# A change to a kernel

A Trainium2 kernel in raw Bass. Each change is traced through the code before it is run; then its result is given, and at the end why.

## The inputs

From the reference program:

~~~python
D_MODEL = 1024
BATCH = 1
SEQ = 256
DEPTH = 2
DA_HEADS = 4
DA_HEAD_DIM = 64
DA_QK_WIDTH = DA_HEADS * 2 * DA_HEAD_DIM
DA_WIDTH = DA_HEADS * 2 * DA_HEAD_DIM
MLA_HEADS = 8
MLA_Q_RANK = 256
MLA_KV_RANK = 128
MLA_NOPE = 64
MLA_ROPE = 32
MLA_V = 64
MLA_QK = MLA_NOPE + MLA_ROPE
MLA_WIDTH = MLA_HEADS * MLA_V
SSM_D_INNER = D_MODEL
SSM_HEAD_DIM = 64
SSM_HEADS = SSM_D_INNER // SSM_HEAD_DIM
SSM_GROUPS = 4
SSM_STATE = 128
SSM_CONV = 4
SSM_CHUNK = 128
SSM_CONV_DIM = SSM_D_INNER + 2 * SSM_GROUPS * SSM_STATE
FFN_DIM = 2816
FFN_CONV = 3
REL_BUCKETS = 32
REL_MAX_DIST = 128
ROPE_THETA = 10000.0
Q_BLOCK = 128
EPS = 1e-6
_IN_SIZES = (DA_QK_WIDTH, DA_QK_WIDTH, DA_WIDTH, MLA_Q_RANK, MLA_KV_RANK, MLA_ROPE,
             SSM_D_INNER, SSM_CONV_DIM, SSM_HEADS, 3 * D_MODEL)
IN_COLS = sum(_IN_SIZES)
_IN_OFFSETS = tuple(int(v) for v in np.cumsum(_IN_SIZES)[:-1])
f32 = jnp.float32
MEM_LEN = 256
HEAD_DIM = 64
N_CONV_GROUPS = 6
CONV_WIDTH = 31
N_Q_HEADS = 6
def setup_inputs(seed=0):
    out = dict(first_inputs(seed))
    for name, value in second_inputs(seed + 1).items():
        if name != "x":
            out[name + "_2"] = value
    return out
def setup_inputs(seed=0):
    import zlib
    import numpy as np
    out = dict(_drawn_inputs(seed))
    spreads = {}
    factors = {'norm_mix': 3.55,
     'norm_ffn': 2.746,
     'da_q_norm': 8.0,
     'da_k_norm': 8.0,
     'da_subln': 7.075,
     'mla_q_a_norm': 8.0,
     'mla_kv_a_norm': 8.0,
     'mla_q_norm': 8.0,
     'mla_k_norm': 8.0,
     'ssm_conv_b': 4.984,
     'ssm_d': 3.295,
     'ssm_norm': 5.755,
     'ffn_conv_b': 3.103,
     'ffn1_norm_2': 5.519,
     'mix_norm_2': 4.972,
     'conv_b_2': 3.063,
     'conv_ln_g_2': 5.706,
     'conv_ln_b_2': 6.28,
     'swa_q_norm_2': 8.0,
     'swa_k_norm_2': 8.0,
     'swa_sinks_2': 36.6,
     'mem_norm_2': 8.0,
     'mem_q_norm_2': 8.0,
     'mem_k_norm_2': 8.0,
     'ffn2_norm_2': 6.052}
    for name, (base, spread) in spreads.items():
        noise = np.random.default_rng([zlib.crc32(name.encode()), seed]).standard_normal(out[name].shape)
        drawn = base * np.exp(spread * noise) if base else spread * noise
        out[name] = __import__('jax').numpy.asarray(drawn.astype(out[name].dtype))
    for name, factor in factors.items():
        out[name] = (out[name] * factor).astype(out[name].dtype)
    return out
~~~

## The kernel

This version passes the check below. Parts that the changes do not touch are left out, as marked.

~~~python
from contextlib import ExitStack
import numpy as np
import concourse.bass as bass
from concourse import mybir
F32 = mybir.dt.float32
I32 = mybir.dt.int32
F32R = mybir.dt.float32r
ALU = mybir.AluOpType
ACT = mybir.ActivationFunctionType
AX = mybir.AxisListType.X
P = 128
T = 256
NC = T // P
D = 1024
KD = D // P
LAYERS = 2
# ... lines 17 to 20 left out
RING = 4
# ... lines 22 to 24 left out
def proj(kind, *js):
    return [("proj", kind, j) for j in js]
def attention(units, at):
    steps = []
# ... lines 29 to 40 left out
def spread(projs, norms, ropes=(), delay=3):
    after = [[] for _ in projs]
    last = {key: projs.index(("proj", *of)) for key, of in norms}
    for key, _ in norms:
        after[last[key]] += [("sq", *key)]
        after[last[key] + 1] += [("sum", *key), ("rs", *key)]
    for key, rope in ropes:
        after[min(last[key] + delay, len(projs) - 1)] += [("rope", *rope)]
    return [s for p, more in zip(projs, after) for s in [p] + more]
# ... lines 50 to 58 left out
XBC_EARLY = 2
FILL_AT = (1, 1, 2, 1, 1, 1, 1, 2, 1, 1, 2, 1, 1, 1, 1, 3, 0, 0)
GATES_AT = (2, 1, 1, 0, 1, 0, 2, 1, 1, 0, 1, 0, 2, 1, 1, 1, 1, 0, 0)
Z = deal(proj("z", *range(8)), Z_AT)
MLA = [s for n in range(4) for s in proj("uq", 2 * n, 2 * n + 1) + Z[2 * n]
       + proj("uk", 2 * n, 2 * n + 1) + (proj("va", 2 + n) if n < 2 else proj("uv", 2 * n - 4, 2 * n - 3))
       + Z[2 * n + 1]]
AT1 = deal(proj("xbc", *range(XBC_EARLY, 16)) + proj("gate", *range(8)), FILL_AT)
for u, n in ((7, 0), (11, 1)):
    AT1[u] = [("sq", "sub", n)] + AT1[u]
    AT1[u + 1] = AT1[u + 1] + [("sum", "sub", n), ("rs", "sub", n)]
def ada(pair, *ks):
    return [("ada", pair, k) for k in ks]
def steps1a(layer):
    early = proj("cq", 0, 1) + proj("ckv", 0) + proj("krdt", 0) + proj("qk", *range(8)) + proj("va", 0, 1)
    steps = spread(early + MLA + proj("xbc", *range(XBC_EARLY)),
# ... lines 75 to 79 left out
    pairs = ["m1", "m2"] + (["n0"] if layer + 1 < LAYERS else [])
    chunks = [c for pair in pairs for c in [ada(pair, k) for k in range(KD)]]
    chunks = [c + ([("adat", c[0][1], 0)] if c[0][2] == KD - 1 else []) for c in chunks]
    total = sum(WIDTH.get(s[1], 8) for s in steps if s[0] == "proj")
    out, t, given = [], 0, 0
    for s in steps:
        out.append(s)
        if s[0] == "proj":
            t += WIDTH.get(s[1], 8)
# ... lines 89 to 93 left out
    if layer == 0:
        made = [("bias", "", b) for b in range(1, BUCKETS)]
        now, out = made[:BIAS_EARLY], out
        rest, mixed, n = made[BIAS_EARLY:], [], 0
        for s in out:
            mixed.append(s)
            if s[0] in ("proj", "ada"):
                n += 1
                if n > 6 and n % 2 == 0 and rest:
                    mixed.append(rest.pop(0))
# ... lines 104 to 107 left out
    return (out + [("pad", "", 4), ("vt", "va", 0), ("vt", "va", 1), ("vt", "vb", 0), ("vt", "vb", 1)]
# ... lines 109 to 111 left out
GATES = deal(proj("gate", *range(8, 24)), GATES_AT)
BRANCH_A = [[("branch", "brA", k) for k in range(4 * n, 4 * n + 4)] for n in range(2)]
STEPS1B = ([("silu", "", 0)] + GATES[0] + [("dt", "", 0)]
# ... lines 115 to 117 left out
           + [s for j in range(8) for s in ([("decay", "", j + 1)] if j < 7 else [])
              + ([("sum", "ssm", j // 2 - 1), ("rs", "ssm", j // 2 - 1)] if j % 2 == 0 and j else [])
              + GATES[11 + j] + (BRANCH_A[j - 6] if j > 5 else [])
              + [("y", "", j)] + ([("gates", "", 0)] if j == 5 else [])
              + ([("sq", "ssm", j // 2)] if j % 2 else [])]
           + [("branch", "brB", 0), ("branch", "brB", 1), ("sum", "ssm", 3), ("rs", "ssm", 3), ("gates", "", 1)]
           + [("branch", "brB", j) for j in range(2, 8)]
           + [("branch", b, j) for b in ("brC", "out") for j in range(8)])
WIDTH = {"uq": 2, "uk": 1, "uv": 1, "brA": 4, "brB": 4, "m0": 16, "m1": 16, "m2": 16, "n0": 16}
# ... lines 127 to 139 stand in the diff
def ranges(blocks, first_tile):
    at, t = {}, first_tile
    for kind, j, n in blocks:
        at[kind, j] = (t, t + n)
# ... lines 144 to 146 left out
    marks, before = {}, first_tile
    real = [b for b in blocks if b[0] != ""]
    for kind, j, n in real:
        t1 = tiles[kind, j][1] if (kind, j, n) != real[-1] else end
        marks[kind, j] = (t1, t1 - before)
        before = t1
# ... lines 153 to 155 left out
def numbered(steps, *wanted):
    return {s: i for i, s in enumerate(s for s in steps if s[0] in wanted)}
class Plan1:
    def __init__(self, layer):
        self.a = steps1a(layer)
        order = self.a + STEPS1B
        self.mix = [(kind, j, j if step == "pad" else WIDTH.get(kind, 8)) for step, kind, j in order
                    if step in ("proj", "branch", "pad", "ada")]
# ... lines 164 to 166 left out
        self.a_slots = max(self.tiles[kind, j][1] for step, kind, j in self.a if step in ("proj", "ada")) // TPS + RING
        self.nseq = {s[1:]: i for s, i in numbered(order, "sq").items()}
        self.rseq = {s[1:]: i for s, i in numbered(order, "rope").items()}
        self.aseq = {s[1]: i for s, i in numbered(order, "adat").items()}
        turns = [s for s in order if s[0] in ("adat", "vt", "xt") or s == ("dt", "", 1)
                 or s[0] == "turn" and head_of(s[2]) is not None]
        self.tseq = {s: i for i, s in enumerate(turns)}
PLANS = [Plan1(l) for l in range(LAYERS)]
# ... lines 175 to 179 left out
BASE1 = [sum(PLANS[i].slots + NJ for i in range(l)) for l in range(LAYERS + 1)]
BASE2 = [BASE1[LAYERS] + l * SLOTS2 for l in range(LAYERS + 1)]
# ... lines 182 to 191 left out
PAR2, NPAR2 = columns(("ffn1_norm", 8), ("mix_norm", 8), ("conv_w", 93), ("conv_b", 3), ("ln_g", 3),
# ... lines 193 to 197 left out
def build(nc, A, out):
    ctx = ExitStack()
    with ctx:
        def sb(name, shape, dt=F32):
            return ctx.enter_context(nc.sbuf_tensor(name, shape, dt))
        bank = [ctx.enter_context(nc.psum_tensor(f"bank{i}", [P, 512], F32)) for i in range(8)]
        ring = sb("ring", [P, RING, SLOT])
        con = sb("con", [P, NCON])
        pars = [sb(f"par{i}", [P, NPARMAX]) for i in range(2)]
        par = pars[0]
        x = sb("x", [P, KD, T])
# ... lines 209 to 222 stand in the diff
            phases["n"] += 1
            work["W"] = phase.enter_context(nc.sbuf_tensor(f"work{phases['n']}", [P, 119 * 256], F32))
            return phase
        phases = {"n": 0}
        used = {"at": 0}
        def cut(n, shape=None):
            a = used["at"]
            used["at"] += n
            assert used["at"] <= 119 * 256, used["at"]
            v = work["W"][:, a:a + n]
            if shape is None:
                return v
            if len(shape) == 2:
                return v.rearrange("p (a b) -> p a b", a=shape[0])
            return v.rearrange("p (a b c) -> p a b c", a=shape[0], b=shape[1])
        sems = {}
        scope = [ctx]
        def S(name):
            if name not in sems:
                sems[name] = scope[-1].enter_context(nc.semaphore(name))
            return sems[name]
# ... lines 244 to 246 left out
        def open_scope():
            scope.append(ExitStack())
        def close_scope():
            for name in [n for n in sems if n not in lasting]:
                del sems[name]
            scope.pop().close()
        def C(name, n=1, k=0, parts=slice(0, P)):
            return con[parts, CON[name] + k:CON[name] + k + n]
        class Engine:
            def __init__(self, eng, name):
                self.e, self.sem, self.name = eng, S(name + "_chain"), name
            def link(self, ins):
                chain[self.name] = chain.get(self.name, 0) + 1
                ins.then_inc(self.sem, 1)
                self.e.wait_ge(self.sem, chain[self.name])
        chain = {}
        def clear_all():
            with nc.Block() as block:
                @block.sync
                def _(sp):
                    for name, s in sems.items():
                        if name not in lasting:
                            sp.sem_clear(s)
# ... lines 270 to 281 left out
        def fetch(sp, g):
            sp.dma_start(ring[:, g % RING, :], A["w"][g]).then_inc(full[g % RING], 16)
        def stream_loop(sp, first, last, sem, value, step, also=None):
            rounds = (last - first) // RING
            with sp.Fori(0, rounds) as i:
                for u in range(RING):
                    sp.wait_ge(sem, i * (RING * step) + (value + u * step))
                    if also is not None:
                        sp.wait_ge(also, i * (RING * step) + (value + u * step))
                    sp.dma_start(ring[:, (first + u) % RING, :], A["w"][bass.ds(i * RING + (first + u), 1)]
                                 ).then_inc(full[(first + u) % RING], 16)
            for g in range(first + rounds * RING, last):
                sp.wait_ge(sem, value + (g - first) * step)
                if also is not None:
                    sp.wait_ge(also, value + (g - first) * step)
# ... lines 297 to 315 left out
        def norm_rs_of(act, a, tag, ps, rs):
            a.link(act.activation(rs[:, :], ps[:, 0:T], ACT.Ln, bias=eps[:, :], scale=1.0 / D))
            act.activation(rs[:, :], rs[:, :], ACT.Exp, scale=-0.5).then_inc(S(tag + "_rs"), 1)
        def refine(dve, v, ps, rs, spare, width, read, count):
            dve.scalar_tensor_tensor(spare, ps, width * EPS, rs, ALU.add, ALU.mult).then_inc(read, 1)
# ... lines 321 to 399 left out
        def ffn_act(act, a, tag, base, conv):
            def one(j, n, w, peel=False, full_n=None):
# ... lines 402 to 412 left out
                if conv:
                    for half in range(2):
                        act.activation(cv[:, j % 2, half, :], up_out(j, half, conv), ACT.Identity,
                                       scale=w(half * 4 + 2), bias=w(half * 4 + 3)).then_inc(S(tag + "_part"), 1)
# ... lines 417 to 490 left out
        def ffn(tag, base, conv, weight, shift, finish, more, load=None):
# ... lines 492 to 494 left out
            def buf(name, shape, dt=F32):
                return phase.enter_context(nc.sbuf_tensor(f"ffn{phases['n']}_{name}", shape, dt))
# ... lines 497 to 500 left out
            with phase, nc.Block() as block:
# ... lines 502 to 513 left out
                def _(act):
# ... lines 515 to 518 left out
                    for j in range(KD):
                        act.wait_ge(ready, j + 1)
                        if shift is not None:
                            act.activation(h[:, j, :], h[:, j, :], ACT.Identity,
                                           bias=shift(j)).then_inc(S(tag + "_h"), 1)
# ... lines 524 to 573 left out
        def mixer1(layer):
# ... lines 575 to 597 left out
            qb, kb = cut(8 * T, (8, T)), cut(8 * T, (8, T))
# ... lines 599 to 629 left out
            def norm_rs_act(act, a, key):
# ... lines 631 to 636 left out
                a.link(act.activation(rsb[parts, n % 2, 0:w_], bank[2][parts, 0:w_], ACT.Ln,
                                      bias=eps[parts, :], scale=1.0 / width))
# ... lines 639 to 662 left out
            def first_half():
                with nc.Block() as block:
                    @block.sync
                    def _(sp):
                        if layer == 0:
                            sp.dma_start(c_raw, A["c"]).then_inc(S("c_in"), 16)
                            sp.dma_start(x[:, :, :], A["x"]).then_inc(S("x_in"), 16)
                            for n, name in enumerate(("pos1", "pos2")):
                                sp.dma_start(pos_i[:, n, :].bitcast(I32), A[name]).then_inc(S("pos_in"), 16)
                            sp.dma_start(pcol_i.bitcast(I32), A["pos1c"]).then_inc(S("pos_in"), 16)
                            sp.dma_start(relb, A["rel"]).then_inc(S("pos_in"), 16)
                            fetch(sp, 0)
                            sp.dma_start(con[:, :], A["con"]).then_inc(S("con_in"), 16)
                            fetch(sp, 1)
                            fetch(sp, 2)
                            for n in range(2):
                                sp.dma_start(pars[n][:, 0:NPAR1], A["par1"][n]).then_inc(S("params_in"), 16)
# ... lines 680 to 690 left out
                    def _(act):
                        a = Engine(act, "act")
                        if layer == 0:
# ... lines 694 to 696 left out
                            act.activation(cact[:, :, 0], c_sig, ACT.Copy).then_inc(S("cact_ready"), 1)
# ... lines 698 to 701 left out
                    def _(pool):
                        if layer == 0:
                            pool.memset(ones[:, :], 1.0).then_inc(S("pool_set"), 1)
                            pool.memset(eps[:, :], EPS).then_inc(S("pool_set"), 1)
                            pool.memset(cact[:, :, :], 0.0).then_inc(S("pool_set"), 1)
# ... lines 707 to 712 left out
            def start_act(act, a):
# ... lines 714 to 719 left out
                for j in range(KD):
                    act.wait_ge(S("m_scaled"), j + 1)
                    act.activation(h[:, j, :], h[:, j, :], ACT.Identity, bias=mod[:, j:j + 1]).then_inc(S("m_h"), 1)
# ... lines 723 to 770 left out
            def bias_dve(dve, b):
# ... lines 772 to 774 left out
                for hd in range(4):
                    dve.wait_ge(S("bias_steps"), 4 * (b - 1) + hd + 1)
                    dve.scalar_tensor_tensor(bias[:, hd, :], hot, reld[:, 4 * b + hd:4 * b + hd + 1],
                                             bias[:, hd, :], ALU.mult, ALU.add).then_inc(S("bias_steps"), 1)
# ... lines 779 to 803 left out
            def steps_pe(pe, steps):
                for step, kind, j in steps:
# ... lines 806 to 818 left out
                    elif step in ("proj", "branch"):
                        t0, t1 = TILES1[kind, j]
                        if step == "proj":
                            i = pj_index[kind, j]
                            if i >= 2:
                                pe.wait_ge(S("pj_free"), i - 1)
                        else:
                            n = br_index[kind, j]
                            i = n + len(pj_index)
                            if n < 2:
                                pe.wait_ge(S("pj_free"), len(pj_index))
# ... lines 830 to 842 left out
                        elif kind in ("uk", "uv"):
                            if (kind, j) == ("uk", 0):
                                norm_ready(pe, ("ckv", 0))
                                pe.wait_ge(S("pj_free"), pj_index["krdt", 0] + 1)
# ... lines 847 to 882 left out
                    elif step == "vt":
                        i = TSEQ[step, kind, j]
                        pe.wait_ge(S("pj_free"), 1 + (pj_index["va", 3] if kind == "va" else pj_index["uv", 3]))
# ... lines 886 to 915 left out
                    elif step == "values" and head_of(j) is not None:
# ... lines 917 to 924 left out
                        if n < 4:
                            out_rows, v_ = slice(0, P), [vat[:, c, n * P:n * P + P] for c in range(2)]
                        else:
                            out_rows = slice(64 * (n % 2), 64 * (n % 2) + 64)
                            v_ = [vbt[:, c, (n - 4) * 64:(n - 4) * 64 + 64] for c in range(2)]
# ... lines 930 to 992 left out
            def steps_act(act, a, steps):
                for step, kind, j in steps:
# ... lines 995 to 1004 left out
                    elif step == "proj":
# ... lines 1006 to 1014 left out
                        act.activation(dst[0:m_rows, :], bank[i % 2][0:m_rows, 0:T], ACT.Copy).then_inc(S("pj_free"), 1)
                    elif step == "sq":
                        blocks = {"q": [("qk", 2 * j + 1)], "k": [("qk", 2 * j + 5)], "cq": [("cq", 1)],
                                  "ckv": [("ckv", 0)], "mq": [("uq", 2 * j + 1)], "mk": [("uk", 2 * j + 1)]}
                        if kind in blocks:
                            act.wait_ge(S("pj_free"), pj_index[blocks[kind][0]] + 1)
# ... lines 1021 to 1032 left out
                    elif step == "scores":
                        act.wait_ge(S("max_ready"), j + 1)
                        for c, cols in enumerate((slice(0, 128), slice(128, 384))):
                            ins = act.activation(probs[:, j % 3, cols], probs[:, j % 3, cols], ACT.Exp,
                                                 bias=nm[:, j % 2, c:c + 1], accum_out=sm[:, j % 2, c:c + 1])
# ... lines 1038 to 1051 left out
                    elif step == "silu":
                        for n in range(8):
                            v_ = flat(xc[:, 2 * n:2 * n + 2, :])
                            act.activation(v_, v_, ACT.Silu).then_inc(S("xc_silu"), 1)
                        for n in range(4):
                            v_ = flat(z[:, 2 * n:2 * n + 2, :])
                            act.activation(v_, v_, ACT.Silu).then_inc(S("z_silu"), 1)
                        act.preload_act_table_set("natural_log_exp_and_others")
                    elif step == "gates":
                        for n in range(8) if j == 0 else range(8, 12):
                            v_ = flat(gates[:, 2 * n:2 * n + 2, :])
                            act.wait_ge(S("pj_free"), pj_index["gate", 2 * n + 1] + 1)
                            act.activation(v_, v_, ACT.Sigmoid).then_inc(S("gate_sig"), 1)
                        if j == 0:
                            act.preload_act_table_set("natural_log_exp_and_others")
                    elif step == "dt" and j == 0:
# ... lines 1068 to 1070 left out
                        act.activation(dtt[HR, :], dtt[HR, :], ACT.Ln, bias=ones[HR, 0:1]).then_inc(S("dt_ln"), 1)
                        act.wait_ge(S("cs_ready"), 1)
                        act.activation(wend[HR, 0:P], cs[HR, 0:P], ACT.Exp, scale=-1.0,
                                       bias=cs[HR, P - 1:P]).then_inc(S("w_exp"), 1)
# ... lines 1075 to 1087 left out
                    elif step == "decay":
                        act.wait_ge(S("seg_ready"), j + 1)
                        v_ = seg[:, j % 2, :, :].rearrange("p a t -> p (a t)")
                        act.activation(v_, v_, ACT.Exp).then_inc(S("seg_exp"), 1)
# ... lines 1092 to 1096 left out
            def steps_dve(dve, v, steps):
                for step, kind, j in steps:
# ... lines 1099 to 1121 left out
                    elif step == "proj" and kind == "xbc":
                        dve.wait_ge(S("pj_free"), pj_index[kind, j] + 1)
# ... lines 1124 to 1202 left out
                    elif step == "decay":
# ... lines 1204 to 1216 left out
                        for hh in range(2):
                            for c in range(2):
                                r = 2 * j + hh
                                v_ = seg[:, j % 2, hh, c * P:c * P + P]
# ... lines 1221 to 1249 left out
            HR = slice(32, 48)
# ... lines 1251 to 1257 left out
            with nc.Block() as block:
                @block.sync
                def _(sp):
                    stream_loop(sp, base + plan.a_slots, base + plan.slots + RING, S("tiles_used"),
# ... lines 1262 to 1290 left out
                            pool.tensor_tensor(merged[:, j, :], merged[:, j, :], tmp[:, i % 2, :],
                                               ALU.add).then_inc(S("merged"), 1)
                @block.vector
                def _(dve):
                    steps_dve(dve, Engine(dve, "dve"), STEPS1B)
# ... lines 1296 to 1302 stand in the diff
            sqb, rsb = cut(1024, (2, 512)), cut(1024, (2, 512))
            ropet = cut(512)
            probs, pt = cut(1536, (3, 512)), cut(1024, (2, 512))
            nm, sm, rc = cut(4, (2, 2)), cut(4, (2, 2)), cut(4, (2, 2))
            nsink, sinkx = cut(6), cut(4, (2, 2))
            TAPS = 31
# ... lines 1309 to 1315 stand in the diff
            NORM = {"mk": (mk, ["mkn", "mkn"]), "qa": (qk[:, 0:2, :], ["qn", "qn"]),
                    "qb": (qk[:, 2:4, :], ["qn", "kn"]), "qm": (qm, ["mqn", "mqn"])}
            rseq = {s[2]: i for i, s in enumerate([s for s in STEPS2 if s[0] == "rope"])}
            nseq = {s[1]: i for i, s in enumerate([s for s in STEPS2 if s[0] == "sq"])}
            tseq = {s: i for i, s in enumerate([s for s in STEPS2 if s[0] in ("vt", "turn")])}
            pj = {(k, j): i for i, (k, j) in enumerate((k, j) for st, k, j in STEPS2 if st == "proj")}
            base, seen = BASE2[layer], set()
            def flat(ap):
                return ap.rearrange("p a t -> p (a t)") if len(ap.shape) == 3 else ap
            def unit(u):
                return ("swa", u // 2, u % 2) if u < 6 else ("mem", (u - 6) // 2, u % 2)
            def parts_of(u):
                return ((0, 128), (128, 384)) if u < 6 else ((0, 256), (256, 512))
# ... lines 1329 to 1335 stand in the diff
                    norm_pe(pe, "mm", bank[2], memh)
                    for step, kind, j in STEPS2:
                        if step == "proj":
                            i = pj[kind, j]
                            t0, t1 = TILES2[kind, j]
                            if i >= 2:
                                pe.wait_ge(S("pj_free"), i - 1)
                            need(pe, seen, base, t0, t1)
                            src = {"mk": memh, "mv": memh, "out": y}.get(kind, h)
# ... lines 1345 to 1351 stand in the diff
                                    pe.wait_ge(S("ov_free"), 5)
                                m = pe.matmul(bank[i % 2][:, 0:T], tile(t0 + k, base), src[:, k, :], start=k == 0,
                                              stop=k == KD - 1)
                            m.then_inc(S("tiles_used"), USED2[kind, j][1])
                            if kind == "out" and j >= 2:
                                next_sum(pe, "o", j - 2)
                        elif step == "sum":
# ... lines 1359 to 1366 left out
                        elif step == "rope":
                            pe.wait_ge(S("norm_done"), nseq[("qa", "qb")[j]] + 1)
# ... lines 1369 to 1372 left out
                        elif step == "vt":
                            i = tseq[step, kind, j]
                            pe.wait_ge(S("pj_free"), pj[("mv", 1) if kind == "mv" else ("v", 0)] + 1)
                            if i:
                                pe.wait_ge(S("tp_free"), i)
                            for b_ in range(2 if kind == "mv" else 1):
                                src = mvf[:, b_, :] if kind == "mv" else vf
                                m = pe.transpose(bank[5][:, b_ * P:b_ * P + P], src[:, j * P:j * P + P], C("ident", P))
                            m.then_inc(S("tp_ready"), 1)
                        elif step == "scores":
# ... lines 1383 to 1391 left out
                            q_, k_ = (qk[rows_, b_, :], qk[rows_, 3, :]) if what == "swa" else \
                                     (qm[rows_, b_, :], mk[rows_, b_, :])
# ... lines 1394 to 1405 left out
                        elif step == "values":
# ... lines 1407 to 1415 left out
                            if what == "swa":
                                v_ = [vt[:, c, 64 * half:64 * half + 64] for c in range(2)]
                                second = slice(P, T)
                            else:
                                v_ = [mvt[:, c, b_ * P + 64 * half:b_ * P + 64 * half + 64] for c in range(2)]
                                second = slice(0, T)
                            pe.matmul(ov[out_rows, 0:T], v_[0], pt[:, j % 2, 0:T], start=True, stop=False,
                                      skip_group_check=True)
                            pe.matmul(ov[out_rows, second], v_[1], pt[:, j % 2, T:T + second.stop - second.start],
# ... lines 1425 to 1432 stand in the diff
                                pe.wait_ge(S("ln_squares"), 1)
                                src, ps = sig, bank[1]
                            for b_ in range(3):
                                m = pe.matmul(ps[:, 0:T], ones[:, :], src[:, b_, :], start=b_ == 0, stop=b_ == 2)
                            m.then_inc(S("ln_sums"), 1)
                    for j in range(KD - 2, KD):
                        next_sum(pe, "o", j)
                    pe.wait_ge(S("o_next_sum"), KD)
                @block.scalar
                def _(act):
# ... lines 1443 to 1449 stand in the diff
                            i = pj[kind, j]
                            act.wait_ge(S("tiles_used"), USED2[kind, j][0])
                            dst = {"mk": lambda: mk[:, j, :], "mv": lambda: mvf[:, j, :],
                                   "ca": lambda: glu[:, j, TAPS - 1:TAPS - 1 + T], "cg": lambda: sig[:, j, :],
                                   "q": lambda: qk[:, j, :], "k": lambda: qk[:, 3, :], "v": lambda: vf,
                                   "qm": lambda: qm[:, j, :]}[kind]()
                            func = ACT.Sigmoid if kind == "cg" else ACT.Copy
                            act.activation(dst, bank[i % 2][:, 0:T], func).then_inc(S("pj_free"), 1)
                            if (kind, j) == ("cg", 2):
                                act.preload_act_table_set("natural_log_exp_and_others")
                        elif step == "sq":
                            n = nseq[kind]
                            act.wait_ge(S("pj_free"), pj[{"mk": ("mk", 1), "qa": ("q", 1), "qb": ("q", 2),
                                                          "qm": ("qm", 1)}[kind]] + 1)
# ... lines 1464 to 1466 left out
                        elif step == "rs":
# ... lines 1468 to 1471 left out
                            a.link(act.activation(rsb[:, n % 2, :], bank[2][:, :], ACT.Ln, bias=eps[:, :],
# ... lines 1473 to 1475 left out
                        elif step == "vt":
                            act.wait_ge(S("tp_ready"), tseq[step, kind, j] + 1)
                            dst, w_ = (mvt[:, j, :], T) if kind == "mv" else (vt[:, j, :], P)
                            act.activation(dst, bank[5][:, 0:w_], ACT.Copy).then_inc(S("tp_free"), 1)
                        elif step == "scores":
# ... lines 1481 to 1483 left out
                            for c, (c0, c1) in enumerate(parts_of(j)):
                                ins = act.activation(probs[:, j % 3, c0:c1], probs[:, j % 3, c0:c1], ACT.Exp,
                                                     bias=nm[:, j % 2, c:c + 1], accum_out=sm[:, j % 2, c:c + 1])
# ... lines 1487 to 1497 left out
                        elif step == "ln" and j == 1:
                            act.wait_ge(S("ln_centred"), 3)
                            act.activation(flat(sig[:, :, :]), flat(cvo[:, :, :]), ACT.Square).then_inc(S("ln_squares"), 1)
                            act.wait_ge(S("ln_sums"), 2)
                            a.link(act.activation(rs_m, bank[1][:, 0:T], ACT.Ln, bias=eps[:, :], scale=1.0 / 384))
                            act.activation(rs_m, rs_m, ACT.Exp, scale=-0.5).then_inc(S("ln_rs"), 1)
                        elif step == "ln" and j == 2:
                            for b_ in range(3):
                                act.wait_ge(S("ln_scaled"), b_ + 1)
                                act.activation(y[:, b_, :], cvo[:, b_, :], ACT.Silu,
                                               bias=p2("ln_b", b_)).then_inc(S("conv_out"), 1)
                    next_squares(act, "o", lambda j: (S("pj_free"), pj["out", j] + 1))
# ... lines 1510 to 1532 stand in the diff
                    v.link(dve.tensor_scalar(nsink, p2("sinks", 0, 6), -1.0, None, ALU.mult))
                    norm_dve(dve, v, "mx", sum_bank, x, lambda j: p2("mix_norm", j), h, "_h")
                    norm_dve(dve, v, "mm", bank[2], mem, lambda j: p2("mem_norm", j), memh, "_h", memh, rs_m)
                    for step, kind, j in STEPS2:
                        if step == "rs":
# ... lines 1538 to 1541 left out
                            for b_ in range(2):
                                ins = dve.scalar_tensor_tensor(src[:, b_, :], src[:, b_, :], p2(cols[b_]),
# ... lines 1544 to 1555 left out
                                q_ = qk[:, 2 * j + b_, :]
                                v.link(dve.tensor_tensor(q_, q_, cos2[:, :], ALU.mult))
                            q_ = flat(qk[:, 2 * j:2 * j + 2, :])
                            dve.tensor_tensor(q_, q_, ropet, ALU.add).then_inc(S("rope_done"), 1)
# ... lines 1560 to 1579 stand in the diff
                        elif step == "ln" and j == 2:
                            dve.wait_ge(S("ln_rs"), 1)
                            refine(dve, v, bank[1][:, 0:T], rs_m, sig[:, 0, :], 384, S("ln_read"), 1)
                            for b_ in range(3):
                                dve.scalar_tensor_tensor(cvo[:, b_, :], cvo[:, b_, :], p2("ln_g", b_), rs_m, ALU.mult,
                                                         ALU.mult).then_inc(S("ln_scaled"), 1)
                        elif step == "scores":
# ... lines 1587 to 1600 left out
                            if j < 6:
# ... lines 1602 to 1605 left out
                                ins = dve.tensor_scalar(sinkx[:, j % 2, :], nm[:, j % 2, :], p2("sinks", hd), None,
# ... lines 1607 to 1617 left out
                        elif step == "proj" and kind == "out":
                            dve.wait_ge(S("tiles_used"), USED2[kind, j][0])
                            dve.tensor_tensor(x[:, j, :], bank[pj[kind, j] % 2][:, 0:T], x[:, j, :],
                                              ALU.add).then_inc(S("pj_free"), 1)
                    dve.wait_ge(S("pj_free"), len(pj))
# ... lines 1623 to 1639 left out
        def next_params(n):
            if n < LAYERS:
                return None
            return lambda sp: sp.dma_start(pars[n % 2][:, 0:NPAR2], A["par2"][n - LAYERS]).then_inc(S("params_in"), 16)
        for layer in range(LAYERS):
            open_scope()
            par = pars[layer % 2]
            mod, acol = mods[:, layer, :], acols[:, layer, :]
            with open_work():
                mixer1(layer)
            ffn("f", BASE1[layer] + PLANS[layer].slots, True, lambda j: acol[:, 8 + j:9 + j],
                lambda j: mod[:, 24 + j:25 + j], lambda j: mod[:, 40 + j:41 + j], RING,
# ... lines 1652 to 1663 stand in the diff
                lambda j: par[:, PAR2["ffn2_norm"] + j:PAR2["ffn2_norm"] + j + 1], None, half,
                RING if layer + 1 < LAYERS else 0)
            final_norm()
            clear_all()
            close_scope()
        with nc.Block() as block:
            @block.sync
            def _(sp):
                sp.dma_start(out, x[:, :, :]).then_inc(S("out_written"), 16)
                sp.wait_ge(S("out_written"), 16)
def tiles_of(w):
    k, m = w.shape
    return w.reshape(k // P, P, m // P, P).transpose(0, 2, 1, 3)
def pad_to(w, rows=None, cols=None):
    out = np.zeros((rows or w.shape[0], cols or w.shape[1]), w.dtype)
    out[:w.shape[0], :w.shape[1]] = w
# ... lines 1680 to 1688 left out
def layer1_tiles(I, l, dst):
    plan = PLANS[l]
    w = I["w_in"][l]
    cut = np.cumsum([0, 512, 512, 512, 256, 128, 32, 1024, 2048, 16, 3072])
    qa, ka, va, cq, ckv, kr, z, xbc, dt, gates = (w[:, a:b] for a, b in zip(cut[:-1], cut[1:]))
    ukv = I["mla_w_ukv"][l].reshape(P, 8, 128)
    source = {
        "qk": tiles_of(np.concatenate([qa, ka], 1)), "va": tiles_of(va), "cq": tiles_of(cq),
# ... lines 1697 to 1709 left out
    tiles.append(np.zeros((plan.slots * TPS - plan.end, P, P), np.float32))
# ... lines 1711 to 1714 left out
def params1(I, l):
    out = np.zeros((P, NPAR1), np.float32)
    def put(name, v):
        v = np.asarray(v)
        out[:v.shape[0], PAR1[name]:PAR1[name] + v.shape[1]] = v
# ... lines 1720 to 1739 left out
def layer2_tiles(I, l, dst):
    w = I["w_in_2"][l]
    cut = np.cumsum([0, 384, 384, 384, 128, 128, 256])
    ca, cg, q, k, v, qm = (w[:, a:b] for a, b in zip(cut[:-1], cut[1:]))
# ... lines 1744 to 1805 left out
def layout(I):
    I = {k: np.asarray(v) for k, v in I.items()}
    feat = lambda a: np.ascontiguousarray(a.reshape(T, KD, P).transpose(2, 1, 0))
    A = {"x": feat(I["x"][0]), "c": np.ascontiguousarray(I["c"][0].reshape(KD, P).T),
# ... lines 1810 to 1812 left out
        A[n] = np.ascontiguousarray(np.broadcast_to(I[key][0][None], (P, T)))
# ... lines 1814 to 1834 left out
~~~

## The check

Each version is built for the chip and then run in the instruction-level simulator with its race detector on. The run must end, and the outputs must be finite and agree with the reference within bounds. A version can fail by a data race, a semaphore race, a deadlock, NaN or inf, wrong values, a read of memory that it has not written, or a refusal by the build. The simulator fills memory that was never written with NaN and refuses most reads of bytes that still belong to an earlier tile.

## Change 1, to the kernel above

~~~diff
--- before.py
+++ after.py
@@ -127,13 +127,23 @@
 CONV_TAPS = (0, 2, 6, 10, 14, 18, 22, 25, 28, 31)
 def conv(n):
     return [("conv", "", n)]
-STEPS2 = (spread(proj("ca", 0, 1, 2) + proj("cg", 0, 1, 2) + proj("k", 0) + proj("q", 2, 0, 1) + proj("v", 0)
-                 + proj("mk", 0, 1) + proj("qm", 0), [(("qb", 0), ("q", 2)), (("qa", 0), ("q", 1)), (("mk", 0), ("mk", 1))],
-                 [(("qb", 0), ("", 1)), (("qa", 0), ("", 0))], 2)
-          + conv(0) + [("vt", "v", 0), ("vt", "v", 1)]
+def after_each(steps, more):
+    out, n = [], 0
+    for s in steps:
+        if s[0] == "proj":
+            out += more.get(n, [])
+            n += 1
+        out.append(s)
+    return out + more.get(n, [])
+PROJ2 = [p for b_ in (2, 0, 1) for p in proj("ca", b_) + proj("cg", b_)] + proj("k", 0) + proj("q", 2, 0, 1) \
+    + proj("v", 0) + proj("mk", 0, 1)
+STEPS2 = (after_each(spread(PROJ2 + proj("qm", 0), [(("qb", 0), ("q", 2)), (("qa", 0), ("q", 1)), (("mk", 0), ("mk", 1))],
+                            [(("qb", 0), ("", 1)), (("qa", 0), ("", 0))], 3),
+                     {6: conv(0), 7: conv(1), 8: conv(2), 10: conv(3), 13: conv(4)})
+          + [("vt", "v", 0), ("vt", "v", 1)]
           + attention(10, [
-              proj("qm", 1) + [("sq", "qm", 0)] + conv(1), conv(2), proj("mv", 0) + [("sum", "qm", 0), ("rs", "qm", 0)],
-              conv(3), proj("mv", 1) + conv(4), [("vt", "mv", 0), ("vt", "mv", 1)] + conv(5), conv(6), conv(7), conv(8),
+              proj("qm", 1) + [("sq", "qm", 0)] + conv(5), proj("mv", 0) + [("sum", "qm", 0), ("rs", "qm", 0)],
+              proj("mv", 1) + conv(6), [("vt", "mv", 0), ("vt", "mv", 1)] + conv(7), conv(8), [], [],
               [("ln", "", 0)], [("ln", "", 1)], [("ln", "", 2)]])
           + proj("out", *range(8)))
 MIX2 = [(kind, j, 8) for step, kind, j in STEPS2 if step == "proj"]
@@ -209,14 +219,15 @@
         h = sb("h", [P, KD, T])
         ones = sb("ones", [P, P])
         eps = sb("eps", [P, 1])
-        cact = sb("cact", [P, KD, 32])
-        mods, acols = sb("mods", [P, LAYERS, 48]), sb("acols", [P, LAYERS, 16])
         rs_x = sb("rs_x", [P, T])
-        cos1 = sb("cos1", [P, T])
-        sin1 = sb("sin1", [P, T])
         cos2 = sb("cos2", [P, T])
         sin2 = sb("sin2", [P, T])
-        bias = sb("bias", [P, 4, 384])
+        first_block = ExitStack()
+        def sb1(name, shape):
+            return first_block.enter_context(nc.sbuf_tensor(name, shape, F32))
+        cos1, sin1, bias = sb1("cos1", [P, T]), sb1("sin1", [P, T]), sb1("bias", [P, 4, 384])
+        cact = sb1("cact", [P, KD, 32])
+        mods, acols = sb1("mods", [P, LAYERS, 48]), sb1("acols", [P, LAYERS, 16])
         work = {}
         def open_work():
             phase = ExitStack()
@@ -1296,7 +1307,7 @@
                     dve.wait_ge(S("br_free"), len(br_index))
         def mixer2(layer):
             used["at"] = 0
-            mem, memh, rs_m = cut(8 * T, (8, T)), cut(8 * T, (8, T)), cut(T)
+            memh, rs_m = cut(8 * T, (8, T)), cut(T)
             mk, mvf, mvt = cut(2 * T, (2, T)), cut(2 * T, (2, T)), cut(2 * T, (2, T))
             qk, vf, vt = cut(4 * T, (4, T)), cut(T), cut(T, (2, P))
             qm = cut(2 * T, (2, T))
@@ -1309,7 +1320,6 @@
             glu = cut(3 * (T + TAPS - 1), (3, T + TAPS - 1))
             sig = cut(3 * T, (3, T))
             cvo = cut(3 * T, (3, T))
-            tap = cut(2 * T, (2, T))
             y = cut(8 * T, (8, T))
             def p2(name, j=0, n=1):
                 return par[:, PAR2[name] + j:PAR2[name] + j + n]
@@ -1329,7 +1339,6 @@
             with nc.Block() as block:
                 @block.sync
                 def _(sp):
-                    sp.dma_start(mem[:, :, :], A["mem"]).then_inc(S("mem_in"), 16)
                     stream_loop(sp, base + NJ + RING, base + NJ + MIX2_SLOTS + RING, S("tiles_used"), TPS, TPS)
                 @block.tensor
                 def _(pe):
@@ -1345,7 +1354,7 @@
                             for k in range(KD):
                                 if (kind, j) == ("mk", 0):
                                     pe.wait_ge(S("mm_h"), k + 1)
-                                if (kind, j) == ("ca", 0):
+                                if i == 0:
                                     pe.wait_ge(S("mx_h"), k + 1)
                                 if (kind, j) == ("out", 0) and k == 0:
                                     pe.wait_ge(S("conv_out"), 3)
@@ -1425,8 +1434,7 @@
                                       start=False, stop=True, skip_group_check=True).then_inc(S("pv_done"), 1)
                         elif step == "ln" and j < 2:
                             if j == 0:
-                                pe.wait_ge(S("taps"), 2 * TAPS)
-                                pe.wait_ge(S("pool_taps"), TAPS)
+                                pe.wait_ge(S("taps"), 3 * TAPS)
                                 src, ps = cvo, bank[0]
                                 pe.wait_ge(S("pj_free"), pj["out", 0])
                             else:
@@ -1443,7 +1451,8 @@
                     a = Engine(act, "act")
                     act.preload_act_table_set("natural_log_exp_and_others")
                     norm_rs_of(act, a, "mx", sum_bank, rs_x)
-                    act.wait_ge(S("mem_in"), 16)
+                    if layer == 0:
+                        act.wait_ge(S("mem_in"), 16)
                     norm_act(act, a, "mm", bank[2], mem, memh, rs_m)
                     for step, kind, j in STEPS2:
                         if step == "proj" and kind != "out":
@@ -1510,23 +1519,7 @@
                 @block.gpsimd
                 def _(pool):
                     pool.memset(glu[:, :, 0:TAPS - 1], 0.0).then_inc(S("glu_zero"), 1)
-                    for b_ in range(3):
-                        pool.wait_ge(S("pj_free"), pj["cg", b_] + 1)
-                        v_ = glu[:, b_, TAPS - 1:TAPS - 1 + T]
-                        pool.tensor_tensor(v_, v_, sig[:, b_, :], ALU.mult).then_inc(S("glu_ready"), 1)
-                    pool.wait_ge(S("glu_ready"), 3)
                     pool.wait_ge(S("glu_zero"), 1)
-                    out_ = cvo[:, 2, :]
-                    pool.tensor_scalar(out_, glu[:, 2, 0:T], p2("conv_w", 2 * TAPS), p2("conv_b", 2), ALU.mult,
-                                       ALU.add).then_inc(S("pool_taps"), 1)
-                    for k in range(1, TAPS):
-                        if k > 2:
-                            pool.wait_ge(S("pool_taps"), k - 1)
-                        pool.tensor_scalar(tap[:, k % 2, :], glu[:, 2, k:k + T], p2("conv_w", 2 * TAPS + k), None,
-                                           ALU.mult).then_inc(S("pool_products"), 1)
-                        pool.wait_ge(S("pool_products"), k)
-                        pool.wait_ge(S("pool_taps"), k)
-                        pool.tensor_tensor(out_, out_, tap[:, k % 2, :], ALU.add).then_inc(S("pool_taps"), 1)
                 @block.vector
                 def _(dve):
                     v = Engine(dve, "dve")
@@ -1560,20 +1553,21 @@
                         elif step == "conv":
                             if j == 0:
                                 dve.wait_ge(S("glu_zero"), 1)
-                                dve.wait_ge(S("glu_ready"), 3)
-                                for b_ in range(2):
+                                for b_ in range(3):
+                                    dve.wait_ge(S("pj_free"), pj["cg", b_] + 1)
+                                    v_ = glu[:, b_, TAPS - 1:TAPS - 1 + T]
+                                    v.link(dve.tensor_tensor(v_, v_, sig[:, b_, :], ALU.mult))
                                     dve.tensor_scalar(cvo[:, b_, :], glu[:, b_, 0:T], p2("conv_w", b_ * TAPS),
                                                       p2("conv_b", b_), ALU.mult, ALU.add).then_inc(S("taps"), 1)
                             with dve.Fori(max(1, CONV_TAPS[j]), CONV_TAPS[j + 1]) as k:
-                                for b_ in range(2):
-                                    dve.wait_ge(S("taps"), k * 2 + (b_ - 1))
+                                for b_ in range(3):
+                                    dve.wait_ge(S("taps"), k * 3 + (b_ - 2))
                                     dve.scalar_tensor_tensor(cvo[:, b_, :], glu[:, b_, bass.ds(k, T)],
                                                              par[:, bass.ds(k + (PAR2["conv_w"] + b_ * TAPS), 1)],
                                                              cvo[:, b_, :], ALU.mult, ALU.add).then_inc(S("taps"), 1)
                         elif step == "ln" and j == 0:
                             dve.wait_ge(S("ln_sums"), 1)
-                            dve.wait_ge(S("taps"), 2 * TAPS)
-                            dve.wait_ge(S("pool_taps"), TAPS)
+                            dve.wait_ge(S("taps"), 3 * TAPS)
                             for b_ in range(3):
                                 dve.scalar_tensor_tensor(cvo[:, b_, :], bank[0][:, 0:T], -1.0 / 384, cvo[:, b_, :],
                                                          ALU.mult, ALU.add).then_inc(S("ln_centred"), 1)
@@ -1652,12 +1646,21 @@
                 None if layer == 0 else next_params(LAYERS))
             clear_all()
             close_scope()
+        first_block.close()
         half = lambda j: 0.5
+        mem = sb("mem", [P, KD, T])
+        def load2(n):
+            def load(sp):
+                if n == 0:
+                    sp.dma_start(mem[:, :, :], A["mem"]).then_inc(S("mem_in"), 16)
+                if n + 1 < LAYERS:
+                    next_params(LAYERS + n + 1)(sp)
+            return load
         for layer in range(LAYERS):
             open_scope()
             par = pars[(LAYERS + layer) % 2]
             ffn("f", BASE2[layer], False, lambda j: par[:, PAR2["ffn1_norm"] + j:PAR2["ffn1_norm"] + j + 1], None, half,
-                RING, next_params(LAYERS + layer + 1) if layer + 1 < LAYERS else None)
+                RING, load2(layer))
             with open_work():
                 mixer2(layer)
             ffn("f2", BASE2[layer] + NJ + MIX2_SLOTS, False,
~~~

### Trace

1. The diff in order:
   - `after_each`, `PROJ2`, `STEPS2`: projections reordered, rope delay 2 to 3, convolution steps moved forward, attention filler list 12 entries to 10.
   - `sb1`: `cos1`, `sin1`, `bias`, `cact`, `mods`, `acols` move to the `first_block` stack.
   - `mixer2` cuts: `mem` and `tap` leave the work buffer.
   - Sync: the per-layer `mem` DMA goes.
   - PE: the `mx_h` wait is keyed on `i == 0`; the `ln` wait becomes `3 * TAPS`.
   - ACT: the `mem_in` wait is for layer 0 only.
   - Pool: only the `glu` memset remains.
   - DVE: GLU product and three convolution blocks.
   - Driver: `first_block.close()`, a lasting `mem`, `load2`.

2. Projection order. `PROJ2` gives ca2=0, cg2=1, ca0=2, cg0=3, ca1=4, cg1=5, k=6, q2=7, q0=8, q1=9, v=10, mk0=11, mk1=12; then qm0=13. `pj`, `MIX2` and `nseq` are derived from `STEPS2`, so indices move together. The first reader of `h` is now ca2, and `if i == 0: pe.wait_ge(S("mx_h"), k + 1)` covers it; left on ("ca", 0) it would have missed. With qm1, mv0 and mv1 there are 17 projections before out, as before, so out 0 keeps bank 1. The weight packer is left out; its keys are still (kind, j).

3. `spread` with delay 3. qb: last 7, sq after 7, sum/rs after 8, rope after 10. qa: last 9, sq after 9, sum/rs after 10, rope after 12. mk: last 12, sq after 12, sum/rs after 13. Index 13 exists. Rope order stays qb then qa, and `norm_done` needs 1 then 2, both given by earlier DVE steps. Does rope qb after rs qa form a cycle? The rs of qa waits on sq and sum, neither needing rope, so none is visible. The rope bank lines are left out.

4. `after_each` puts conv(0) before k, conv(1) before q2, conv(2) before q0, conv(3) before v, conv(4) before qm0. The fillers hold conv(5) to conv(8), so each of 0 to 8 occurs once and in order, before ln 0.

5. GLU on DVE. For b_=0, 1, 2 the waits on `pj_free` are `pj["cg", b_] + 1` = 4, 6, 2. ACT increments once per projection in its strict FIFO, so each count covers both ca and cg of that block. Could PE or ACT need DVE first to reach 6? PE needs `mx_h`, from norm steps ahead of `STEPS2`, and bank freeing by ACT. No cycle. The product goes through `v.link`, which waits on its completion before `tensor_scalar` reads `glu`; the VectorE page of the Trainium skill says that same-engine read-after-write is unsafe without such a wait, and here it is present. The 30 zero columns are covered by `glu_zero`.

6. `taps`. Setup gives 3. Operation (k, b_) raises it to 3k+b_+1, and needs (k-1, b_), which is 3k+b_-2.
   - k=1: waits 1, 2, 3.
   - k=15: waits 43, 44, 45, with 45 operations before it.
   - k=30: waits 88, 89, 90; the end is 93.
   - Ranges: conv(0) 1 to 2, conv(1) 2 to 6, conv(8) 28 to 31.
   Both ln waits ask 93 = `3 * TAPS`. No remaining wait on `pool_taps` or `glu_ready` is printed. The later `sig` overwrite by the ACT Square follows `ln_centred`, after the DVE products.

7. ACT tables. The preload after ("cg", 2) now comes before the Sigmoids of cg0 and cg1. Would these read the wrong table? The ScalarE page of the Trainium skill says that a miss gives garbage, but that a back-end pass puts a load before every activation that needs one. The first Sigmoid already followed a natural-log preload with no explicit load, so cost changes, not values.

8. Pool: the memset, its increment, and a wait for 1 on its own queue. The removed waits guarded Pool's own products and `tap`; DVE now carries the replacements of steps 5 and 6.

9. `first_block`. The tensors sit above `sin2`; work buffers open and close above them. `mods` and `acols` serve `mixer1` and the first ffn loop; the second loop passes shift `None` and `par` columns. The printed `mixer2` rope uses `cos2`. Freed: 256+256+1536+256+96+32 = 2432 floats per partition; `mem` takes 2048. No growth.

10. `mem`. Layer 0's ffn issues its DMA with `mem_in` += 16; `clear_all` does not run between that ffn and `mixer2`. ACT waits 16, then squares `mem`; DVE reads later through the norm chain. The previous users of the bytes lie in earlier blocks. In layer 1 no new load occurs and no wait is needed. Is `mem` intact? `norm_dve` receives source `mem`, destination `memh` and spare `memh`; no printed line writes `mem`. `load2(0)` also issues par2[1] into `pars[1]`, as `next_params(3)` did; `load2(1)` issues nothing.

11. Attention fillers. Old: 3+6+3 = 12. New: 2+5+3 = 10, while `attention(10, ...)` keeps ten units. Does `attention` need units+2 entries? Its body is left out. `FILL_AT` has 18 entries ending in two zeros, which would fit sixteen units plus two drain slots and an index per slot. A body that indexes every slot would raise an error while building; one that tolerates a short list would only run ln earlier. The printed lines do not decide it. The two explicit empty entries show the list was counted.

12. With ln at slots 7 to 9, PE still waits `pj["out", 0]` = 17 and 93 taps before bank 0. All 17 projections precede slot 3, and conv(8) is at slot 4, so the waits can be met. Unit 6 needs `mvt`, made at slot 3, and `mk`, normalised before attention.

13. Weighing: the riskiest new access is DVE's read and rewrite of `glu` with `sig`, closed by the `pj_free` waits 4, 6, 2 and `v.link`. The persistent `mem` is closed by the layer 0 wait and the lack of a writer. The open matter is the filler length in unprinted code, a possible build error. The forecast is a pass.

Verdict before the run: it passes the check (chance of passing: 70 in 100).

### Result

The version passed the check. It also gave the right result on a Trainium2 chip.

## Why change 1 passed

A near version failed with a data race:

~~~text
RaceCondition: Single-core race (core 0)
READ(h) without proper synchronization with prior op WRITE(h) which is DVE instruction #1644, but this READ is only synchronized with DVE instructions through #1639.
Prior Instruction I-10627 : DVE TensorScalarPtr wait:S[dve_chain]>=5 out=[dt.float32@h_set:[[2048, 128], [1, 256]]] in=[dt.float32@x_set:[[2048, 128], [1, 256]], dt.float32@par0_set+8:[[604, 128], [1, 1]], dt.float32@rs_x_set:[[256, 128], [1, 256]]] op0=AluOpType.mult reverse0=False op1=AluOpType.mult reverse1=False apply_transpose=False is_tensor_scalar_addr=False is_scalar_tensor_tensor=True is_tensor_tensor_scan=False negate_second_output=False  update:S[mx_h]++1
[cut]
~~~

From that version to this one:

~~~diff
--- before.py
+++ after.py
@@ -1355,5 +1355,5 @@
                                 if (kind, j) == ("mk", 0):
                                     pe.wait_ge(S("mm_h"), k + 1)
-                                if (kind, j) == ("ca", 0):
+                                if i == 0:
                                     pe.wait_ge(S("mx_h"), k + 1)
                                 if (kind, j) == ("out", 0) and k == 0:
~~~

The reordering makes `proj("ca", 2)` the first projection, so block 2 of `ca` is PE's first reader of `h` (source `get(kind, h)`). DVE writes `h` in the "mx" norm, and each product write raises `mx_h`. The passing version waits under `if i == 0:`, so projection 0 waits for `mx_h` at `k + 1` before each matmul, whichever block comes first; later projections follow on PE's queue.

The near version differs only in `if (kind, j) == ("ca", 0):`. In the new order ca 0 has index 2, so the matmuls of ca 2 and cg 2 have no `mx_h` wait. The message fits: the write is DVE instruction #1644, I-10627, a product of `x`, `par0_set+8` and `rs_x` into `h` that updates `S[mx_h]`; the READ is ordered with DVE only through #1639. The reader's id is cut; it is likely a matmul of ca 2. In the old order ca 0 came first, so the same condition protected it.

The deciding rule is the message's: a read must be synchronized with the prior write. The architecture page agrees that engines meet only through semaphores. The near version on a chip: not run.

The trace in hindsight. Step 2 decided it: it recounted the indices, named ca2 as the first reader of `h`, and foresaw that a wait left on ("ca", 0) "would have missed", which is the near version's race. The recounts agree: 17 projections before out, waits 4, 6 and 2 on `pj_free`, 93 taps, 2432 floats freed against 2048 taken, 12 fillers cut to 10. Step 11 left open the unprinted body of `attention`, with a guess about drain slots; the pass settles that ten entries build. Steps 2, 3 and 10 also leaned on left-out lines (weight packer, rope banks, norm chain), and the result settles these. Step 13 called the `glu` access the riskiest; the near run points to `mx_h`, which step 2 had closed.

To carry over. When a change reorders steps, check each wait keyed to a named step as "the first reader": find which step now reads the buffer first on that engine and whether the wait moved with it.
